# A change to a kernel

A Trainium2 kernel in raw Bass. Each change is traced through the code before it is run; then its result is given, and at the end why.

## The inputs

From the reference program:

~~~python
D_MODEL = 1024
BATCH = 1
SEQ = 1024
DEPTH = 1
CHUNK = 64
CONV_DIM = 512
CONV_WIDTH = 31
SB_HEADS = 8
SB_HEAD_DIM = 64
SB_DIM = SB_HEADS * SB_HEAD_DIM
Q_BLOCK = 128
N_BRANCH = 2
PEER_HEADS = 8
PEER_KEY_DIM = 256
PEER_HALF = PEER_KEY_DIM // 2
N_KEYS = 128
N_EXPERTS = N_KEYS * N_KEYS
PEER_TOPK = 16
TOKEN_BLOCK = 128
LN_EPS = 1e-5
DEEPNORM_ALPHA = (2.0 * DEPTH) ** 0.25
DEEPNORM_BETA = (8.0 * DEPTH) ** -0.25
COL_CONV = 0
COL_Q = COL_CONV + 2 * CONV_DIM
COL_K = COL_Q + SB_DIM
COL_V = COL_K + SB_DIM
COL_GATE = COL_V + SB_DIM
IN_COLS = COL_GATE + N_BRANCH * D_MODEL
kernel_name = "hybrid_conv_stickbreak_peer_deepnorm"
_drawn_inputs = setup_inputs
def setup_inputs(seed: int = 0) -> dict:
    key = jax.random.key(seed)
    ks = jax.random.split(key, 24)
    L, D = DEPTH, D_MODEL
    f32 = jnp.float32
    nrm = lambda k, shape, s: jax.random.normal(k, shape, f32) * s
    x = jax.random.normal(ks[0], (BATCH, SEQ, D), f32)
    w_in = nrm(ks[1], (L, D, IN_COLS), D ** -0.5)
    col_scale = jnp.ones((IN_COLS,), f32).at[COL_V:COL_GATE].set(DEEPNORM_BETA)
    w_in = w_in * col_scale
    b_in = nrm(ks[2], (L, IN_COLS), 0.02)
    conv_w_dw = nrm(ks[3], (L, CONV_WIDTH, CONV_DIM), CONV_WIDTH ** -0.5)
    conv_b_dw = nrm(ks[4], (L, CONV_DIM), 0.02)
    conv_ln_g = 1.0 + nrm(ks[5], (L, CONV_DIM), 0.02)
    conv_ln_b = nrm(ks[6], (L, CONV_DIM), 0.02)
    conv_w_pw2 = nrm(ks[7], (L, CONV_DIM, D), DEEPNORM_BETA * CONV_DIM ** -0.5)
    conv_b_pw2 = nrm(ks[8], (L, D), 0.02)
    sb_w_o = nrm(ks[9], (L, SB_DIM, D), DEEPNORM_BETA * SB_DIM ** -0.5)
    w_out = nrm(ks[10], (L, D, D), DEEPNORM_BETA * D ** -0.5)
    b_out = nrm(ks[11], (L, D), 0.02)
    ln1_g = 1.0 + nrm(ks[12], (L, D), 0.02)
    ln1_b = nrm(ks[13], (L, D), 0.02)
    peer_w_q = nrm(ks[14], (L, D, PEER_HEADS * PEER_KEY_DIM), D ** -0.5)
    peer_keys_1 = nrm(ks[15], (L, PEER_HEADS, N_KEYS, PEER_HALF), PEER_HALF ** -0.5)
    peer_keys_2 = nrm(ks[16], (L, PEER_HEADS, N_KEYS, PEER_HALF), PEER_HALF ** -0.5)
    peer_u = nrm(ks[17], (L, N_EXPERTS, D), D ** -0.5)
    peer_v = nrm(ks[18], (L, N_EXPERTS, D), DEEPNORM_BETA)
    ln2_g = 1.0 + nrm(ks[19], (L, D), 0.02)
    ln2_b = nrm(ks[20], (L, D), 0.02)
    return {"x": x, "w_in": w_in, "b_in": b_in,
            "conv_w_dw": conv_w_dw, "conv_b_dw": conv_b_dw,
            "conv_ln_g": conv_ln_g, "conv_ln_b": conv_ln_b,
            "conv_w_pw2": conv_w_pw2, "conv_b_pw2": conv_b_pw2,
            "sb_w_o": sb_w_o, "w_out": w_out, "b_out": b_out,
            "ln1_g": ln1_g, "ln1_b": ln1_b,
            "peer_w_q": peer_w_q, "peer_keys_1": peer_keys_1, "peer_keys_2": peer_keys_2,
            "peer_u": peer_u, "peer_v": peer_v,
            "ln2_g": ln2_g, "ln2_b": ln2_b}
def setup_inputs(seed=0):
    import zlib
    import numpy as np
    out = dict(_drawn_inputs(seed))
    spreads = {}
    factors = {'b_in': 3.204,
     'conv_b_dw': 3.484,
     'conv_ln_g': 4.199,
     'conv_ln_b': 4.323,
     'conv_b_pw2': 2.834,
     'ln2_g': 2.836,
     'ln2_b': 2.949}
    for name, (base, spread) in spreads.items():
        noise = np.random.default_rng([zlib.crc32(name.encode()), seed]).standard_normal(out[name].shape)
        drawn = base * np.exp(spread * noise) if base else spread * noise
        out[name] = __import__('jax').numpy.asarray(drawn.astype(out[name].dtype))
    for name, factor in factors.items():
        out[name] = (out[name] * factor).astype(out[name].dtype)
    return out
~~~

## The kernel

This version passes the check below. Parts that the changes do not touch are left out, as marked.

~~~python
import math
from contextlib import ExitStack
import concourse.bass as bass
from concourse import mybir
F32 = mybir.dt.float32
F32R = mybir.dt.float32r
BF16 = mybir.dt.bfloat16
U32 = mybir.dt.uint32
ALU = mybir.AluOpType
ACT = mybir.ActivationFunctionType
AX_X = mybir.AxisListType.X
P = 128
D = 1024
S = 1024
KD = D // P
NB = S // P
HALF = 512
# ... lines 18 to 20 left out
PAD = TAPS - 1
HEADS = 8
DH = 64
PAIRS = HEADS // 2
PH = 8
NKEY = 128
# ... lines 27 to 32 left out
BLK = 4
QUAD = 32
# ... lines 35 to 56 left out
UNITS = [(p, b) for p in range(PAIRS) for b in range(BLK, NB)]
NU = len(UNITS)
GROUP = 4
TURNS = NB * PH
# ... lines 61 to 70 left out
def width(n):
    return (NB - UNITS[n][1]) * P
# ... lines 73 to 105 left out
def build(nc, xT_d, x_d, w_proj_d, w_v_d, w_mix_d, w_out_d, slabs_d, uv_d, cols_d, bv_d,
          b_out_d, ln1_g_d, ln1_b_d, ln2_g_d, ln2_b_d, out_d):
    ctx = ExitStack()
    with ctx:
# ... lines 110 to 193 left out
        kq_late = at(24, 2, NB, P)
# ... lines 195 to 203 left out
        ln2_b_bc = at(188, D)
        pre2 = at(192, D)
        onehot = at(196, TOPK, 2 * TOPK)
        onehot_row = at(196, HALF)
        cand = at(198, TOPK, TOPK)
        diag = at(199, DIAGS, QUAD)
# ... lines 210 to 214 left out
        two_eyes = at(203.5, 2 * P)
        ident = two_eyes[:, 0:P]
        quad_eye = at(204.5, QUAD)
# ... lines 218 to 241 left out
        ps = ctx.enter_context(nc.psum_tensor("ps", [P, 8, HALF], F32))
# ... lines 243 to 320 left out
        odd_copied = sem("odd_copied")
        merged = sem("merged")
# ... lines 323 to 326 left out
        out_ready = sem("out_ready")
# ... lines 328 to 330 left out
        stored = sem("stored")
# ... lines 332 to 366 left out
        def row_of(pb):
            return ((pb + BLK) % NB) * P
        @block.sync
        def _(sp_eng):
# ... lines 371 to 387 left out
            def load_conv(c, j):
# ... lines 389 to 392 left out
                src = w_proj_d[2 * c + j, :, :].rearrange("p (a b) -> p a b", b=HALF)
                sp_eng.dma_start(kT[:, 2 * j:2 * j + 2, 0:HALF], src).then_inc(wconv_in[j], 16)
# ... lines 395 to 416 left out
            sp_eng.dma_start(x_in[0], x_d[row_of(0):row_of(0) + P, :]).then_inc(x_loaded, 16)
# ... lines 418 to 425 left out
            def load_x(pb):
                sp_eng.wait_ge(x1_ready, pb)
                sp_eng.dma_start(x_in[pb // BLK], x_d[row_of(pb):row_of(pb) + P, :]).then_inc(x_loaded, 16)
            def store_out(pb):
                sp_eng.wait_ge(out_ready, pb + 1)
                sp_eng.dma_start(out_d[row_of(pb):row_of(pb) + P, :], pre2).then_inc(stored, 16)
            def load_w_late(m):
                if m >= 2:
                    sp_eng.wait_ge(branch_late, m - 1)
                sp_eng.dma_start(w_mix_late[m % 2], w_mix_d[m, :, :]).then_inc(wgate_in[m % 2], 16)
            def load_part(i):
                if i >= 4:
                    sp_eng.wait_ge(part_done, i - 3)
                if i < 2 * PAIRS:
                    src = w_proj_d[(3 * CC + i) if i < PAIRS else (2 * CC + i - PAIRS), :, :]
                else:
                    k = 2 * (i - 2 * PAIRS)
                    src = w_v_d[:, k:k + 2, :]
                sp_eng.dma_start(w_part[i % 4], src).then_inc(w_part_in[i % 4], 16)
            def load_xT_late(p):
                sp_eng.wait_ge(z_late, 2 * BLK * (p + 1))
                sp_eng.dma_start(xT_late[:, 2 * p:2 * p + 2, :], xT_d[:, 2 * p:2 * p + 2, 1, :]).then_inc(xT_in[p], 16)
            def load_wout_late(q):
                sp_eng.dma_start(w_out_late[q], w_out_d[:, 2 * q:2 * q + 2, :]).then_inc(w_part_in[q], 16)
            load_slab(0)
            load_x(1)
            load_slab(1)
            load_slab(2)
            load_x(2)
            load_x(3)
            load_slab(3)
            sp_eng.wait_ge(wout_done, BLK)
            sp_eng.dma_start(ln2_g_bc, ln2_g_d.partition_broadcast(P)).then_inc(rows2_in, 16)
            sp_eng.dma_start(ln2_b_bc, ln2_b_d.partition_broadcast(P)).then_inc(rows2_in, 16)
            for i in range(4, LATE_SLAB):
                if i - 4 < 2 * (CC - 1):
                    load_conv((i - 2) // 2, 1 - i % 2)
                load_slab(i)
            sp_eng.wait_ge(y_read, 1)
            load_part(0)
            sp_eng.wait_ge(score_psum, LATE_SLAB)
            for i in range(1, 4):
                load_part(i)
            sp_eng.wait_ge(conv_late_done, CC)
            sp_eng.dma_start(bv_bc, bv_d.partition_broadcast(P)).then_inc(bv_late_in, 16)
            store_out(0)
            for i in range(4, PARTS):
                load_part(i)
            load_xT_late(0)
            store_out(1)
            for p in range(1, PAIRS):
                load_xT_late(p)
            last_unit = PAIRS * BLK - 1
            sp_eng.wait_ge(att_late_done, 2 * last_unit + 2)
            sp_eng.wait_ge(turned_late, 4 * last_unit + 2)
            load_w_late(0)
            sp_eng.wait_ge(turned_late, 4 * last_unit + 4)
            sp_eng.wait_ge(y_read, 2)
            load_w_late(1)
            sp_eng.wait_ge(values_late, 2 * last_unit + 2)
            load_wout_late(0)
            load_w_late(2)
            sp_eng.wait_ge(idx_ready, START + 3 * PH)
            sp_eng.dma_start(x_in[1], x_d[row_of(BLK):row_of(BLK) + P, :]).then_inc(x_loaded, 16)
            sp_eng.dma_start(b_out_bc[1], b_out_d.partition_broadcast(P)).then_inc(rows_late_in, 16)
            sp_eng.dma_start(ln1_g_bc[1], ln1_g_d.partition_broadcast(P)).then_inc(rows_late_in, 16)
            sp_eng.dma_start(ln1_b_bc[1], ln1_b_d.partition_broadcast(P)).then_inc(rows_late_in, 16)
            load_w_late(3)
            load_w_late(4)
            store_out(2)
            load_w_late(5)
            load_w_late(6)
            load_w_late(7)
            sp_eng.wait_ge(branch_late, KD - 1)
            load_wout_late(1)
            sp_eng.wait_ge(gate_late_psum, 2 * KD)
            load_wout_late(2)
            load_wout_late(3)
            load_x(BLK + 1)
            load_x(BLK + 2)
            sp_eng.wait_ge(wout_done, BLK + 3)
            load_slab(LATE_SLAB)
            load_x(BLK + 3)
            load_slab(LATE_SLAB + 1)
            load_slab(LATE_SLAB + 2)
# ... lines 511 to 519 stand in the diff
                pool.sem_inc(s, START)
            for j in range(CC):
                pool.memset(conv_in[:, j, HALF:HALF + PAD], 0.0).then_inc(pad_ready, 1)
            pool.memset(mean_w[1], 1.0 / CONV).then_inc(consts, 1)
            pool.memset(zeros[:, :], 0.0).then_inc(consts, 1)
            pool.memset(two_eyes, 0.0).then_inc(pool_step, 1)
            pool.memset(quad_eye, 0.0).then_inc(pool_step, 1)
            pool.iota(iota_i[:, :], pattern=[[1, TOPK]], base=0, channel_multiplier=0).then_inc(consts, 1)
            def ones_where(tile, n, base):
                return pool.affine_select(out=tile, in_=tile, compare_op=ALU.not_equal, fill=1.0, base=base,
                                          pattern=[[-1, n]], channel_multiplier=1)
            pool.wait_ge(pool_step, 2)
            for r in range(P // QUAD):
                last = ones_where(quad_eye, QUAD, -r * QUAD)
                if r < 3:
                    last.then_inc(pool_step, 1)
                    pool.wait_ge(pool_step, 3 + r)
            last.then_inc(consts, 1)
            ones_where(two_eyes[:, 0:P], P, 0).then_inc(consts, 1)
            ones_where(two_eyes[:, P:2 * P], P, 0).then_inc(consts, 1)
            pool.wait_ge(v_read, BLK)
            pool.memset(starts[:, P:HALF], 0.0).then_inc(starts_ready, 1)
            pool.tensor_copy(starts[:, 0:P], ident).then_inc(starts_ready, 1)
            for k in range(2):
                pool.memset(stick[:, k, 0:1], 0.0).then_inc(stick_zero, 1)
            with pool.Fori(0, TURNS) as t:
                wait_alone(pool, idx_ready, START + t + 1, consts)
                for s in range(TOPK):
                    if s % RING == 0:
                        pool.tensor_copy(idx_now[:, s:s + RING],
                                         idx_f[:, s:s + RING]).then_inc(idx_copied, 1)
                        wait_alone(pool, idx_copied, START + t * 2 + (s // RING + 1), consts)
                    wait_alone(pool, expert_used[s % RING], START + t * 2 + s // RING, consts)
                    pool.indirect_dma_start(
                        out=ring[:, s % RING, :], out_offset=None, in_=uv_d,
                        in_offset=bass.IndirectOffsetOnAxis(ap=idx_now[:, s:s + 1], axis=0),
                    ).then_inc(gathered[s % RING], 16)
        @block.tensor
        def _(pe):
            pe.wait_ge(consts, 6)
            with pe.Fori(0, 4) as it:
                for j in range(4):
                    pe.wait_ge(w1_split, it * 4 + j + 1)
                    pe.wait_ge(psum_read[j], START + it)
                    for k in range(KD):
                        if j == 0:
                            pe.wait_ge(x_split, k + 1)
                        last = split_products(ps[:, 2 * j + 1, :], (w1_hi_r[:, j, k, :], w1_lo_r[:, j, k, :]),
                                              (x_hi_r[:, k, :], x_lo_r[:, k, :]), k == 0, k == KD - 1)
                    last.then_inc(proj_done, 1)
            def value_block(b):
                j = b % 4
                if j % 2 == 1:
                    pe.wait_ge(psum_read[j // 2], START + CC)
                for k in range(KD):
                    if b == BLK:
                        pe.wait_ge(wv_split, k + 1)
                    ts = slice(j * P, (j + 1) * P)
                    last = split_products(ps[:, j, :], (x_hi_r[:, k, ts], x_lo_r[:, k, ts]),
                                          (wv_hi_r[:, k, :], wv_lo_r[:, k, :]), k == 0, k == KD - 1)
                last.then_inc(v_done, 1)
            def conv_mean(h, bank):
                for c in range(CC):
                    last = nc.tensor.matmul(ps[:, bank, :], mean_w[h], conv_h[h][:, c, :], start=(c == 0), stop=(c == CC - 1))
                last.then_inc(mean_done, 1)
            def conv_var(h, bank):
                for c in range(CC):
                    pe.wait_ge(squared, CC * (1 - h) + c + 1)
                    last = nc.tensor.matmul(ps[:, bank, :], mean_w[h], conv_sq[h][:, c, :], start=(c == 0), stop=(c == CC - 1))
                last.then_inc(var_done, 1)
            for b in range(BLK, NB):
                value_block(b)
            pe.wait_ge(psum_read[2], START + CC)
            pe.wait_ge(psum_read[3], START + CC)
            def scores_of(n):
                p, b = UNITS[n]
                w = width(n)
                if n == 0:
                    pe.wait_ge(v_read, 2)
                else:
                    pe.wait_ge(beta_done, 2 * n)
                for hd in range(2):
                    r = slice(hd * DH, (hd + 1) * DH)
                    last = nc.tensor.matmul(ps[:, hd, 0:w], q_early[r, p, (b - BLK) * P:(b - BLK + 1) * P],
                                            kT[r, p, b * P:S], start=True, stop=True, skip_group_check=True)
# ... lines 605 to 617 left out
            def values_of(n):
# ... lines 619 to 626 left out
                for m in range(NB - b):
                    for hd in range(2):
                        r = slice(hd * DH, (hd + 1) * DH)
                        last = nc.tensor.matmul(ps[r, 4 + p % 2, (b - BLK) * P:(b - BLK + 1) * P],
                                                v_block(b + m)[:, p * P + hd * DH:p * P + (hd + 1) * DH],
                                                att_kq[:, 2 * (n % 2) + hd, m * P:(m + 1) * P],
                                                start=(m == 0), stop=(b + m == NB - 1), skip_group_check=True)
                last.then_inc(av_done, 1)
            def gate_group(n):
# ... lines 636 to 639 left out
                for k in range(KD):
                    ws = slice(g * D + k * P, g * D + (k + 1) * P)
# ... lines 642 to 662 left out
            for m in range(KD):
# ... lines 664 to 666 left out
                for y, src in ((0, conv_h[1]), (1, q_early)):
                    for k in range(CC):
                        o = y * HALF + k * P
                        last = nc.tensor.matmul(ps[:, 2 * (m % 3) + y, :], w_branch[:, m % 4, o:o + P],
                                                src[:, k, :], start=(k == 0), stop=(k == CC - 1))
# ... lines 672 to 686 left out
                        last = nc.tensor.matmul(ps[:, bank + h, :], mixT[c][:, j, k, :],
                                                w[:, h * HALF:(h + 1) * HALF],
                                                start=(k == 0), stop=(k == KD - 1))
                if k1 == KD:
                    last.then_inc(wout_done, 1)
            def transposes(pb):
                c, j = pb // BLK, pb % BLK
                bank = (4, 4, 6, 4)[j] if c == 0 else 4 + 2 * (j % 2)
                pe.wait_ge(x1_ready, BLK if pb == 2 else pb + 1)
                if pb == 3:
                    pe.wait_ge(x1T_ready, 2)
                for k in range(KD):
                    last = nc.tensor.transpose(ps_flat[:, bank * HALF + k * P:bank * HALF + (k + 1) * P],
                                               x1[c][:, j, k * P:(k + 1) * P], ident)
                last.then_inc(x1T_psum, 1)
            def queries_block(i):
                c, _ = SLABS[i]
                pe.wait_ge(slab_in, 16 * (i + 1))
                pe.wait_ge(x1T_ready, 1 if c == 0 else BLK + 3)
                if c == 1:
                    pe.wait_ge(score_ready, i)
                w = slab[c][:, 0:KD * 2 * P].rearrange("p (a b) -> p a b", b=2 * P)
                for half in range(2):
                    for k in range(KD):
                        last = nc.tensor.matmul(ps[:, 4, half * P:(half + 1) * P], w[:, k, half * P:(half + 1) * P],
                                                x1T[:, 0, k, :], start=(k == 0), stop=(k == KD - 1))
                last.then_inc(q_psum, 2)
            def queries_chunk(i, half, k0, k1):
                c, _ = SLABS[i]
                j0, j1 = slab_blocks(i)
                if k0 == 0:
                    pe.wait_ge(slab_in, 16 * (i + 1))
                    pe.wait_ge(x1T_ready, BLK * (c + 1))
                    pe.wait_ge(score_ready, i)
                w = slab[c][:, 0:KD * 2 * P].rearrange("p (a b) -> p a b", b=2 * P)
                for k in range(k0, k1):
                    last = nc.tensor.matmul(ps[:, 4 + half, j0 * P:j1 * P], w[:, k, half * P:(half + 1) * P],
                                            x1T[:, j0:j1, k, :], start=(k == 0), stop=(k == KD - 1))
                if k1 == KD:
                    last.then_inc(q_psum, 1)
            def scores(i):
                c, _ = SLABS[i]
                j0, j1 = slab_blocks(i)
                pe.wait_ge(q_ready, 2 * i + 2)
                if i >= 1:
                    pe.wait_ge(score_ready, i)
                if ALONE <= i < LATE_SLAB:
                    pe.wait_ge(glu_late_done, (i - ALONE) // 2 + 1)
                keys = slab[c][:, KD * 2 * P:KD * 2 * P + 2 * NKEY]
                for j in range(j0, j1):
                    for half in range(2):
                        if slab_alone(i):
                            q, out = qT_block[:, half, :], ps[:, 5, half * P:(half + 1) * P]
                        else:
                            o = (j % 2) * 2 * P + half * P
                            q, out = qT_chunk[c][:, half, j * P:(j + 1) * P], ps[:, 6 + j // 2, o:o + P]
                        last = nc.tensor.matmul(out, q, keys[:, half * P:(half + 1) * P], start=True, stop=True,
                                                skip_group_check=True)
                last.then_inc(score_psum, 1)
            def experts(t, g):
                pe.wait_ge(diag_ready, t * TOPK + 2 * g + 2)
                for turn in range(4):
                    s, h = 2 * g + turn // 2, turn % 2
                    cs = slice(D + h * HALF, D + (h + 1) * HALF)
                    for r in range(P // QUAD):
                        out = (r + turn) % 4 * QUAD
                        rows = slice(r * QUAD, (r + 1) * QUAD)
                        last = nc.tensor.matmul(ps[out:out + QUAD, y_bank(t // PH) + turn, :], diag[rows, s % DIAGS, :],
                                                ring[rows, s % RING, cs], start=False, stop=False, skip_group_check=True)
                    if h == 1:
                        last.then_inc(expert_used[s % RING], 1)
            def clear_y(pb):
                if pb <= BLK and pb >= 1:
                    pe.wait_ge(y_read, pb)
                if pb == BLK + 1:
                    pe.wait_ge(score_ready, len(SLABS))
                if pb > BLK + 1:
                    pe.wait_ge(y_read, pb - 1)
                for bank in range(4):
                    nc.tensor.matmul(ps[:, y_bank(pb) + bank, :], zeros[:, 0:P], zeros[:, :], start=True, stop=True,
# ... lines 767 to 777 stand in the diff
                    pe.wait_ge(w_part_in[i % 4], (i // 4 + 1) * 16)
                    if i == 0:
                        pe.wait_ge(xT_part_in, 16)
                        pe.wait_ge(score_ready, LATE_SLAB)
                    if i >= 2:
                        pe.wait_ge(part_read, i - 1)
                w = w_part[i % 4].rearrange("p (a b) -> p a b", b=P)
                for k in range(k0, k1):
                    last = nc.tensor.matmul(ps[:, 4 + i % 2, :], w[:, k, :], xT_part[:, k, :],
                                            start=(k == 0), stop=(k == KD - 1))
                if k1 == KD:
                    last.then_inc(part_done, 1)
            def part_values(k):
                i = 2 * PAIRS + k // 2
                if k % 2 == 0:
                    pe.wait_ge(w_part_in[i % 4], (i // 4 + 1) * 16)
                w = w_part[i % 4].rearrange("p (a b) -> p a b", b=HALF)
                for b in (2, 3, 0, 1):
                    if k == 0 and b == 2:
                        pe.wait_ge(std_done, 2)
                    if k == 0 and b == 0:
                        pe.wait_ge(part_read, 2 * PAIRS)
                    last = nc.tensor.matmul(ps[:, 4 + b, :], xT_part[:, k, b * P:(b + 1) * P], w[:, k % 2, :],
                                            start=(k == 0), stop=(k == KD - 1))
                if k % 2 == 1:
                    last.then_inc(part_done, 1)
            def late_conv_mean():
                pe.wait_ge(conv_late_done, CC)
                pe.wait_ge(consts, 7)
                pe.wait_ge(score_ready, LATE_SLAB)
                conv_mean(0, 6)
            def late_products(c, i):
                k, g = i % KD, i < KD
                if i == 0:
                    pe.wait_ge(score_ready, ALONE + 2 * c)
                if i == 0 and c == 0:
                    pe.wait_ge(xT_part_in, 16)
                    pe.wait_ge(x1T_ready, BLK)
                if k == 0:
                    pe.wait_ge(wconv_in[int(g)], 16 * (c + 1))
                last = nc.tensor.matmul(ps[:, 6 + int(g), :], w_conv[int(g)][k // CC][:, k % CC, :], xT_part[:, k, :],
                                        start=(k == 0), stop=(k == KD - 1))
                if k == KD - 1:
                    last.then_inc(conv_g_psum if g else conv_a_psum, 1)
            def stick_scores(u, hd):
                p, b = late_unit(u)
                w = (NB - b) * P
                if u == 0 and hd == 0:
                    pe.wait_ge(part_read, 2 * PAIRS)
                    pe.wait_ge(values_read, BLK)
                else:
                    pe.wait_ge(tanh_done, 2 * u + hd)
                r = slice(hd * DH, (hd + 1) * DH)
                for c0 in range(0, w, HALF):
                    c1 = min(c0 + HALF, w)
                    last = nc.tensor.matmul(ps[:, 4 + c0 // HALF, 0:c1 - c0], q_late[r, p, b * P:(b + 1) * P],
                                            kT[r, p, b * P + c0:b * P + c1], start=True, stop=True, skip_group_check=True)
                last.then_inc(z_late, 1)
            def stick_turns(u, hd, g):
                _, b = late_unit(u)
                i = 2 * u + hd
                pe.wait_ge(att_late_done, i + 1)
                if 2 * i + g >= 1:
                    pe.wait_ge(kq_late_done, 2 * i + g)
                for m in range(4 * g, min(4 * g + 4, NB - b)):
                    last = nc.tensor.transpose(ps[:, 6, (m % 4) * P:(m % 4 + 1) * P],
                                               tanh_late[hd][:, m * P:(m + 1) * P], ident)
                last.then_inc(turned_late, 1)
            def stick_values(u, hd):
                p, b = late_unit(u)
                i = 2 * u + hd
                pe.wait_ge(kq_late_done, 2 * i + 2)
                if b == 0 and hd == 0 and p >= 1:
                    pe.wait_ge(heads_out, p)
                r = slice(hd * DH, (hd + 1) * DH)
                for m in range(NB - b):
                    last = nc.tensor.matmul(ps[r, 7, b * P:(b + 1) * P],
                                            v_block(b + m)[:, p * P + hd * DH:p * P + (hd + 1) * DH],
                                            kq_late[:, hd, m, :], start=(m == 0), stop=(b + m == NB - 1),
                                            skip_group_check=True)
# ... lines 858 to 977 left out
            merge(NB - 1)
        @block.scalar
        def _(act):
# ... lines 981 to 1101 left out
            def q_chunk_out(i, half):
                c, _ = SLABS[i]
                j0, j1 = slab_blocks(i)
                act.wait_ge(q_psum, 2 * i + half + 1)
                nc.scalar.activation(qT_chunk[c][:, half, j0 * P:j1 * P], ps[:, 4 + half, j0 * P:j1 * P],
                                     ACT.Copy).then_inc(q_ready, 1)
            def score_out(i):
# ... lines 1109 to 1111 left out
                if c == 1 and j1 > 1:
                    act.wait_ge(x1_ready, NB)
                if j0 == 0:
                    r = c * BLK * PH + h
                    act.wait_ge(idx_ready, START + r)
                    src = ps[:, 5 if slab_alone(i) else 6, 0:2 * NKEY]
                    last = nc.scalar.activation(live, src, ACT.Copy)
# ... lines 1119 to 1126 left out
            def expert_weights(t, g, steps):
# ... lines 1128 to 1134 left out
                for s in (s0, s0 + 1):
                    f = s - DIAGS
                    act.wait_ge(expert_used[f % RING], START + t * 2 + (f // RING + 1 if f >= 0 else 0))
                    nc.scalar.activation(diag[:, s % DIAGS, :], quad_eye, ACT.Copy,
                                         scale=wcol[:, s:s + 1]).then_inc(diag_ready, 1)
            def odd_out(pb):
                for s in (RING - 1, RING - 3):
                    act.wait_ge(expert_used[s], START + (pb + 1) * 2 * PH)
                if pb >= 1:
                    act.wait_ge(stored, pb * 16)
                act.wait_ge(idx_ready, START + min((pb + 1) * PH + 1, TURNS))
                y = y_bank(pb)
                nc.scalar.activation(pre2.rearrange("p (a b) -> p a b", b=HALF), ps[:, y + 1:y + 4:2, :],
                                     ACT.Copy).then_inc(odd_copied, 1)
                nc.scalar.activation(onehot_row, ps[:, y + 2, :], ACT.Copy).then_inc(odd_copied, 1)
# ... lines 1150 to 1170 left out
            def stick_tanh(u, hd):
                _, b = late_unit(u)
                w = (NB - b) * P
# ... lines 1174 to 1186 left out
            def stick_kq(u, hd, g):
                _, b = late_unit(u)
                i = 2 * u + hd
                n = min(4, NB - b - 4 * g) * P
# ... lines 1191 to 1297 left out
            odd_out(NB - 1)
            finish_std(NB - 1)
        @block.vector
        def _(dve):
# ... lines 1302 to 1319 left out
            def conv_tap(steps, c, k):
                tap = c * TAPS + C_CW + k
                src = conv_in[:, c, PAD - k:PAD - k + HALF]
                out = conv_h[1][:, c, :]
                if k == 0:
                    ins = nc.vector.tensor_scalar(out, src, cols[:, tap:tap + 1], cols[:, C_CB + c:C_CB + c + 1],
                                                  ALU.mult, ALU.add)
                else:
                    ins = nc.vector.scalar_tensor_tensor(out=out, in0=src, scalar=cols[:, tap:tap + 1], in1=out,
                                                         op0=ALU.mult, op1=ALU.add)
# ... lines 1330 to 1333 left out
            def glu(c):
# ... lines 1335 to 1337 left out
                nc.vector.scalar_tensor_tensor(out=conv_in[:, c, 0:HALF], in0=ps[:, a0 + 1, :],
                                               scalar=cols[:, C_A + c:C_A + c + 1], in1=glu_gate[:, c, :], op0=ALU.add,
# ... lines 1340 to 1346 left out
            def value_out(b):
# ... lines 1348 to 1350 left out
                nc.vector.tensor_tensor(v_early[:, b - BLK, :], ps[:, b % 4, :], bv_early, ALU.add).then_inc(v_read, 1)
            def split_gates(m):
                for g in range(2):
                    gs = slice(g * D, (g + 1) * D)
# ... lines 1355 to 1394 left out
            value_out(NB - 1)
            def break_stick(n, hd):
                w = width(n)
                dve.wait_ge(rest_done, 2 * n + hd + 1)
                nc.vector.tensor_tensor_scan(stick[:, hd, 1:w], rest[:, hd, 0:w - 1], starts[:, 0:w - 1], 0.0,
                                             ALU.mult, ALU.add).then_inc(stick_done, 1)
# ... lines 1401 to 1421 left out
            def mix(m):
# ... lines 1423 to 1427 left out
                nc.vector.scalar_tensor_tensor(out=gate_a, in0=ps[:, bank, :].rearrange("p (b t) -> p b t", t=P),
                                               scalar=cols[:, m + C_PW:m + C_PW + 1], in1=gate_a, op0=ALU.add, op1=ALU.mult)
# ... lines 1430 to 1432 left out
                nc.vector.tensor_tensor(gate_a, gate_a, gate_b, ALU.add).then_inc(mixed, 1)
# ... lines 1434 to 1439 left out
                nc.vector.bn_aggr(mv[:, :], stats[:, :, :].rearrange("p a b -> p (a b)")).then_inc(var_ready, 1)
            def norm_scale(tile, steps, std_ready, turn):
                dve.wait_ge(std_ready, turn + 1)
                steps.link(nc.vector.reciprocal(rstd[:, :], std[:, :]))
                steps.link(nc.vector.tensor_scalar(tile, tile, mv[:, 0:1], rstd[:, 0:1], ALU.subtract, ALU.mult))
            def x1_pre(pb):
                c, j = pb // BLK, pb % BLK
                bank = 6 if c == 0 else 4 + 2 * (j % 2)
                steps = Steps(dve, ln1_step, pb * 5)
                dve.wait_ge(wout_done, pb + 1)
                dve.wait_ge(x_loaded, (pb + 1) * 16)
                nc.vector.scalar_tensor_tensor(out=x_in[c], in0=x_in[c], scalar=ALPHA,
                                               in1=ps_flat[:, bank * HALF:(bank + 2) * HALF],
                                               op0=ALU.mult, op1=ALU.add).then_inc(pre_read, 1)
                dve.wait_ge(pre_read, pb + 1)
                steps.link(nc.vector.tensor_tensor(x_in[c], x_in[c], b_out_bc[c], ALU.add))
                norm_stats(x_in[c], steps, var1_ready)
                assert steps.n == 2
            def x1_norm(pb):
                c, j = pb // BLK, pb % BLK
                steps = Steps(dve, ln1_step, pb * 5 + 2)
                norm_scale(x_in[c], steps, std1_ready, pb)
                steps.link(nc.vector.tensor_tensor(x_in[c], x_in[c], ln1_g_bc[c], ALU.mult))
                nc.vector.tensor_tensor(x1[c][:, j, :], x_in[c], ln1_b_bc[c], ALU.add).then_inc(x1_ready, 1)
                assert steps.n == 3
            def x1_block(pb):
                x1_pre(pb)
                x1_norm(pb)
            dve.wait_ge(consts, 6)
            nc.vector.tensor_copy(iota16[:, :], iota_i[:, :]).then_inc(iota_ready, 1)
            dve.wait_ge(iota_ready, 1)
            def score_of(r):
                b, h = r // PH % BLK, head_of(r)
                return live if b == 0 else store[:, b - 1, h, :]
            def topk_half(steps, r, half, k):
                s_half = score_of(r)[:, half * NKEY:(half + 1) * NKEY]
                top = top_v[:, half, 8 * k:8 * k + 8]
                steps.link(nc.vector.max(top, s_half))
                steps.link(nc.vector.max_index(top_i[:, half, 8 * k:8 * k + 8], top, s_half))
                if k == 0:
                    steps.link(nc.vector.match_replace(s_half, top, s_half, NEG))
            def topk_pairs(steps, r, k):
                cf = cand.rearrange("p a b -> p (a b)")
                top = top_s[:, 8 * k:8 * k + 8]
                if k == 0:
                    steps.link(nc.vector.tensor_tensor(cand, top_v[:, 0, :].unsqueeze(2).to_broadcast([P, TOPK, TOPK]),
                                                       top_v[:, 1, :].unsqueeze(1).to_broadcast([P, TOPK, TOPK]), ALU.add))
                steps.link(nc.vector.max(top, cf))
                steps.link(nc.vector.max_index(pos[:, 8 * k:8 * k + 8], top, cf))
                if k == 0:
                    steps.link(nc.vector.match_replace(cf, top, cf, NEG))
                if k == 1:
                    nc.vector.tensor_scalar(soft, top_s[:, :], top_s[:, 0:1], None, ALU.subtract).then_inc(shifted, 1)
            def expert_index(steps, r, k):
                oh = onehot.rearrange("p k (a j) -> p k a j", a=2)
                if k == 0:
                    nc.vector.tensor_scalar(top_i[:, 0, :], top_i[:, 0, :], 7, None, ALU.logical_shift_left)
                    nc.vector.tensor_scalar(pos_ab[:, :, 0], pos[:, :], 4, None, ALU.logical_shift_right)
                    steps.link(nc.vector.tensor_scalar(pos_ab[:, :, 1], pos[:, :], 15, None, ALU.bitwise_and))
                    steps.link(nc.vector.tensor_tensor(
                        oh, pos_ab[:, :, :].unsqueeze(3).to_broadcast([P, TOPK, 2, TOPK]),
                        iota16[:, :].unsqueeze(1).unsqueeze(1).to_broadcast([P, TOPK, 2, TOPK]), ALU.is_equal))
                if k == 1:
                    steps.link(nc.vector.tensor_tensor(
                        oh, oh, top_i[:, :, :].unsqueeze(1).to_broadcast([P, TOPK, 2, TOPK]), ALU.mult))
                    dve.wait_ge(idx_copied, START + r * 2)
                    nc.vector.tensor_reduce(idx_f, onehot, AX_X, ALU.add).then_inc(idx_ready, 1)
            def softmax(r):
                dve.wait_ge(exp_ready, r + 1)
                nc.vector.reciprocal(rden[:, :], den[:, :]).then_inc(soft_step, 1)
                dve.wait_ge(soft_step, r + 1)
                nc.vector.tensor_scalar(gates[:, r % (BLK * PH), :], soft, rden[:, 0:1], None,
                                        ALU.mult).then_inc(gates_ready, 1)
            def dots(t, g):
                c, j = t // (BLK * PH), t // PH % BLK
                for s in range(2 * g, 2 * g + 2):
                    dve.wait_ge(gathered[s % RING], (t * 2 + (s // RING + 1)) * 16)
                    last = nc.vector.scalar_tensor_tensor(
                        out=ring[:, s % RING, 0:D], in0=x1[c][:, j, :], scalar=1.0, in1=ring[:, s % RING, 0:D],
                        op0=ALU.mult, op1=ALU.mult, accum_out=hcol[:, s:s + 1])
                last.then_inc(dots_done, 1)
            def y_out(pb):
                c, j = pb // BLK, pb % BLK
                dve.wait_ge(merged, pb + 1)
                nc.vector.scalar_tensor_tensor(out=pre2, in0=x1[c][:, j, :], scalar=ALPHA, in1=ps_flat[:, y_bank(pb) * HALF:(y_bank(pb) + 2) * HALF],
                                               op0=ALU.mult, op1=ALU.add).then_inc(y_read, 1)
            def finish(pb, part):
                if part == 0:
                    dve.wait_ge(y_read, pb + 1)
                    norm_stats(pre2, Steps(dve, ln2_step, pb * 4), var2_ready)
                if part == 1:
# ... lines 1531 to 1538 stand in the diff
                dve.wait_ge(conv_a_psum, c + 1)
                if c == 0:
                    nc.vector.memset(mean_w[0], 1.0 / CONV).then_inc(consts, 1)
                dve.wait_ge(glu_gate_ready, c + 1)
                nc.vector.scalar_tensor_tensor(out=conv_in_late[:, 0:HALF], in0=ps[:, 6, :], scalar=cols[:, C_A + c:C_A + c + 1],
                                               in1=glu_late, op0=ALU.add, op1=ALU.mult).then_inc(glu_late_done, 1)
                nc.vector.tensor_copy(conv_in_late[:, HALF:HALF + PAD], pads[c]).then_inc(tap_late_step, 1)
                dve.wait_ge(tap_late_step, c * TAPS + 1)
            def late_tap(i):
                c, k = divmod(i, TAPS)
                tap = C_CW + c * TAPS + k
                src, out = conv_in_late[:, PAD - k:PAD - k + HALF], conv_h[0][:, c, :]
                if k == 0:
                    ins = nc.vector.tensor_scalar(out, src, cols[:, tap:tap + 1], cols[:, C_CB + c:C_CB + c + 1],
                                                  ALU.mult, ALU.add)
                else:
                    ins = nc.vector.scalar_tensor_tensor(out=out, in0=src, scalar=cols[:, tap:tap + 1], in1=out,
                                                         op0=ALU.mult, op1=ALU.add)
                if k == TAPS - 1:
                    ins.then_inc(conv_late_done, 1)
                else:
                    ins.then_inc(tap_late_step, 1)
                    dve.wait_ge(tap_late_step, c * TAPS + k + 2)
            def values_out(b):
                if b == 0:
                    dve.wait_ge(part_done, PARTS)
                    dve.wait_ge(bv_late_in, 16)
                nc.vector.tensor_tensor(v_late[:, b, :], ps[:, 4 + b, :], bv_bc, ALU.add).then_inc(values_read, 1)
            def late_starts():
                nc.vector.memset(starts_late[:, P:S], 0.0)
                nc.vector.memset(stick_late[:, 0:1], 0.0)
                nc.vector.tensor_copy(starts_late[:, 0:P], ident).then_inc(starts_late_step, 1)
                dve.wait_ge(starts_late_step, 1)
            def late_stick(u, hd):
                _, b = late_unit(u)
                w = (NB - b) * P
                i = 2 * u + hd
                dve.wait_ge(rest_late_done, i + 1)
                if i >= 1:
                    dve.wait_ge(att_late_done, i)
                nc.vector.tensor_tensor_scan(stick_late[:, 1:w], rest_late[:, hd, 0:w - 1], starts_late[:, 0:w - 1], 0.0,
                                             ALU.mult, ALU.add).then_inc(stick_late_done, 1)
                dve.wait_ge(stick_late_done, i + 1)
                nc.vector.scalar_tensor_tensor(out=tanh_late[hd][:, 0:w], in0=tanh_late[hd][:, 0:w], scalar=1.0,
                                               in1=stick_late[:, 0:w], op0=ALU.add, op1=ALU.mult).then_inc(att_late_done, 1)
            def late_mixed(m):
                dve.wait_ge(gate_late_ready, 2 * m + 2)
                dve.wait_ge(branch_late, m + 1)
                nc.vector.scalar_tensor_tensor(out=gate_late[:, 0, :], in0=ps[:, 6, :], scalar=cols[:, m + C_PW:m + C_PW + 1],
                                               in1=gate_late[:, 0, :], op0=ALU.add, op1=ALU.mult)
                nc.vector.tensor_tensor(gate_late[:, 1, :], ps[:, 7, :], gate_late[:, 1, :],
                                        ALU.mult).then_inc(mix_late_step, 1)
                dve.wait_ge(mix_late_step, m + 1)
                nc.vector.tensor_tensor(mixT[1][:, :, m, :], gate_late[:, 0, :].rearrange("p (b t) -> p b t", t=P),
                                        gate_late[:, 1, :].rearrange("p (b t) -> p b t", t=P),
                                        ALU.add).then_inc(mixed_late, 1)
            def beside(t, g):
                G = t * STEPS + g
                c, odd = divmod(t - 1, 2)
                if 0 <= c < CC and odd == 0 and g == 6:
                    late_glu(c)
                c, o = divmod(G - PH - STEPS + 1, 2 * STEPS)
                if 0 <= c < CC and 0 <= o < 2 * STEPS - 1:
                    for i in range(o * TAPS // 15, (o + 1) * TAPS // 15):
                        late_tap(c * TAPS + i)
                if t == 10 and 1 <= g < 1 + CC:
                    if g == 1:
                        dve.wait_ge(mean_done, 2)
                    conv_centre_one(0, 6, g - 1)
                if t == 11 and g == 0:
                    conv_rstd(0)
                if t == 11 and 1 <= g < 1 + CC:
                    conv_scale_one(0, g - 1)
                if G == PART0 + 24:
                    for b in range(BLK):
                        values_out(b)
                if G == ATT0:
                    late_starts()
                for u in range(PAIRS * BLK):
                    for hd in range(2):
# ... lines 1619 to 1631 left out
            def pick(r, part, steps):
                k = part % 2
                if part == 0:
                    dve.wait_ge(score_ready, slab_of(r) + 1)
                if part < 4:
                    topk_half(steps, r, part // 2, k)
                elif part < 6:
# ... lines 1639 to 1644 left out
            for part in range(8):
                pick(0, part, steps)
# ... lines 1647 to 1674 left out
            y_out(NB - 1)
            for part in range(4):
                finish(NB - 1, part)
# ... lines 1678 to 1726 left out
~~~

## The check

Each version is built for the chip and then run in the instruction-level simulator with its race detector on. The run must end, and the outputs must be finite and agree with the reference within bounds. A version can fail by a data race, a semaphore race, a deadlock, NaN or inf, wrong values, a read of memory that it has not written, or a refusal by the build. The simulator fills memory that was never written with NaN and refuses most reads of bytes that still belong to an earlier tile.

## Change 1, to the kernel above

~~~diff
--- before.py
+++ after.py
@@ -511,9 +511,13 @@
             store_out(3)
             for i in range(LATE_SLAB + 3, len(SLABS)):
                 load_slab(i)
-            for pb in range(BLK, NB):
+            for pb in range(BLK, NB - 1):
                 store_out(pb)
-            sp_eng.wait_ge(stored, 16 * NB)
+            for half in range(2):
+                hs = slice(half * HALF, (half + 1) * HALF)
+                sp_eng.wait_ge(out_ready, NB + half)
+                sp_eng.dma_start(out_d[row_of(NB - 1):row_of(NB - 1) + P, hs], pre2[:, hs]).then_inc(stored, 16)
+            sp_eng.wait_ge(stored, 16 * (NB + 1))
         @block.gpsimd
         def _(pool):
             for s in psum_read + expert_used + [idx_ready, idx_copied]:
@@ -767,11 +771,17 @@
                                      skip_group_check=True)
             def merge(pb):
                 y = y_bank(pb)
-                pe.wait_ge(odd_copied, 2 * pb + 2)
                 for turn, part, start in ((1, pre2[:, 0:HALF], True), (3, pre2[:, HALF:2 * HALF], False),
                                           (2, onehot_row, False)):
-                    last = nc.tensor.matmul(ps[:, y + turn % 2, :], two_eyes[:, turn * QUAD:turn * QUAD + P], part,
-                                            start=start, stop=False, skip_group_check=True)
+                    if turn == 1:
+                        pe.wait_ge(odd_copied, 2 * pb + 1)
+                    if turn == 2:
+                        pe.wait_ge(odd_copied, 2 * pb + 2)
+                    for r in range(P // QUAD):
+                        src = (r + turn) % 4 * QUAD
+                        rows, out = slice(src, src + QUAD), slice(r * QUAD, (r + 1) * QUAD)
+                        last = nc.tensor.matmul(ps[out, y + turn % 2, :], quad_eye[rows, :], part[rows, :], start=start,
+                                                stop=False, skip_group_check=True)
                 last.then_inc(merged, 1)
             def part_columns(i, k0, k1):
                 if k0 == 0:
@@ -1531,8 +1541,12 @@
                     norm_scale(pre2, Steps(dve, ln2_step, pb * 4 + 1), std2_ready, pb)
                 if part == 2:
                     Steps(dve, ln2_step, pb * 4 + 3).link(nc.vector.tensor_tensor(pre2, pre2, ln2_g_bc, ALU.mult))
-                if part == 3:
+                if part == 3 and pb + 1 < NB:
                     nc.vector.tensor_tensor(pre2, pre2, ln2_b_bc, ALU.add).then_inc(out_ready, 1)
+                if part == 3 and pb + 1 == NB:
+                    for half in range(2):
+                        hs = slice(half * HALF, (half + 1) * HALF)
+                        nc.vector.tensor_tensor(pre2[:, hs], pre2[:, hs], ln2_b_bc[:, hs], ALU.add).then_inc(out_ready, 1)
             def late_glu(c):
                 if c >= 1:
                     dve.wait_ge(conv_late_done, c)
~~~

### Trace

1. The diff, in order.
   - Sync queue: the last block's store splits into two column halves of `pre2`. It waits on `out_ready` at `NB + half`, and the final wait on `stored` becomes 16·9 = 144.
   - PE `merge`: three K=128 matmuls with `two_eyes` become twelve K=32, M=32 matmuls with `quad_eye`. They touch banks y and y+1. The one wait on `odd_copied` becomes two, at 2·pb+1 and 2·pb+2.
   - DVE `finish` part 3: for the last block the add of `ln2_b_bc` splits into halves, each incrementing `out_ready`.

2. Store counts. Blocks 0 to 6 each add one to `out_ready`, giving 7. Block 7 adds one per half, giving 8 and then 9. The queue waits for 8, then 9. Does the first store read columns the vector engine still writes? It reads columns 0:512 after 8, while the second add writes 512:1024, so the bytes are disjoint. `stored` gets seven increments of 16 (0 to 3 earlier, 4 to 6 in the loop) and two more: 9·16 = 144. The final wait asks for the whole total, so two DMAs in flight on one semaphore do no harm there.

3. Is another wait on `stored` upset? `odd_out(7)` waits for 112, which is stores 0 to 6. The two new increments need `out_ready` at 8, which follows `merged` at 8, which follows `odd_out(7)`. They cannot fill that count early. Both half adds follow the part 2 multiply; its `Steps(...).link` is the same step that stood before the whole add. The body of `Steps` is not printed, but it covers all of `pre2` as it did. The DRAM slices cover 0:512 and 512:1024 of rows `row_of(7)`, the whole block.

4. Values of the new merge. The old stationary slice `two_eyes[:, turn*32:turn*32+128]` has a one where (p − turn·32) mod 128 equals i, so output row i receives part row (i + 32·turn) mod 128. In the new code, output quadrant r takes rows of quadrant (r+turn)%4 through a 32×32 identity. With turn 1, r=0: source rows 32:64 go to output 0:32. With r=3: source quadrant 0 goes to 96:128. Turn 3, r=0 takes 96:128; turn 2, r=1 takes 96:128. The permutations agree, and they undo the placement `out = (r + turn) % 4 * QUAD` in `experts`.

5. Is `quad_eye` an identity in every quadrant when PE reads it? `ones_where(quad_eye, QUAD, -r * QUAD)` for r = 0..3 fills where p − 32r − j = 0. The fourth pass increments `consts`. PE starts at `consts` 6: mean_w, zeros, iota, quad_eye and both halves of two_eyes make exactly six before the later vector increment. ScalarE only reads `quad_eye` afterwards in printed lines. Operands are fp32 [32,32] and [32,512], starting at partitions 0/32/64/96, with output [32,512] in one bank. That is the form `experts` uses.

6. Accumulation bits. The Trainium skill's PSUM page says a first matmul clears the bits of its bank on the quadrants it writes. Turn 1 with `start=True` touches quadrant r only, so r=1 does not clear quadrant 0. Turn 3 adds to bank y+1 with set bits. Turn 2 adds to bank y, where the expert sums have set bits. The numbers are right if the writes land in order.

7. The split wait. ScalarE copies banks y+1 and y+3 into `pre2` and increments `odd_copied`, then copies bank y+2 into `onehot_row` and increments again. At 2·pb+1 the first copy is complete, so writing bank y+1 and reading `pre2` are ordered. The second copy may still read bank y+2 while PE writes y+1, a different bank. Turn 2 waits for 2·pb+2 before reading `onehot_row`. `merged` sits on the last matmul, and matmuls complete in program order, so `y_out` is covered.

8. Row tiles. Turn 1 issues these (row tile, output quadrant) pairs into bank y+1: (1,0), (2,1), (3,2), (0,3). Turn 3 issues into the same bank: (3,0), (0,1), (1,2), (2,3). Quadrant 0 is written by row tile 1 and then by row tile 3, only four instructions later. Does anything separate them? Waits exist only under `if turn == 1` and `if turn == 2`; none stands before turn 3. The PSUM page of the Trainium skill states that two TensorE writes from different row tiles of one tiling mode into one bank × quadrant raise a collision, at four or more fp32 columns; here there are 512. Queue order does not help, since small tiles run concurrently.

9. Does `experts` have the same pattern? There bank y+turn receives quadrant (r+turn)%4 always from row tile r. For turn 1, quadrant 0 always comes from row tile 3. Four row tiles share a bank but never a quadrant. `scores_of` puts the two 64-row tiles in banks 0 and 1, and `stick_scores` waits on `tanh_done` between heads. So printed passing code does not supply this case. The old merge used all 128 rows and had no distinct row tiles.

10. Turn 2 on bank y: quadrant 0 was last written by row tile 0 in `experts`. `odd_out` waits on `expert_used` for ring slots `RING - 1` and `RING - 3` before copying, and PE waits on that copy, so those writes are over. Only turns 1 and 3 meet.

11. Weighing. The store split, the counts, the permutation and the flags hold. What remains is bank y+1, written quadrant by quadrant from two different row tiles with no wait, in all eight merges. If the detector follows the bank rule for row tiles, the first merge is reported as a PSUM conflict. If it takes TensorE writes as ordered by their queue, the sums are right and the version passes. The forecast is a data race, with real room for a pass.

Verdict before the run: it fails with a data race (chance of passing: 38 in 100).

### Result

The version failed with a data race.

~~~text
PsumBankConflict: PSUM bank conflict (core 0): PE WRITE(ps) and the earlier PE WRITE(ps) both use PSUM bank 1, partitions 0-31, and nothing orders them: the earlier instruction is PE instruction #2535 and engine PE is only synchronized with PE instructions through #2534. PSUM collision: two Tensor Engine matmuls from different row tiles (stationary operands at SBUF partitions 32 and 96, tiling mode 32x32) write the same PSUM bank quadrant (partitions 0-31 and 0-31) without ordering. The PE array runs different row tiles of one tiling mode concurrently; on trn2 this is NRT error 1004 (PSUM_COLLISION) at 4 or more fp32 columns per matmul and silently wrong sums at 1-2 columns.
Prior Instruction I-3075 :  PE Matmult wait:S[odd_copied]>=1 out=[dt.float32@ps_set+512:[[4096, 32], [1, 512]]] in=[dt.float32@arena_high_set+917504:[[27904, 32], [1, 512]], dt.float32@arena_high_set+920704:[[27904, 32], [1, 32]]] start_tensor_calc=True stop_tensor_calc=False tile_size=(32, 32) tile_position=(32, 0) 
Current Instruction I-3079 :  PE Matmult out=[dt.float32@ps_set+512:[[4096, 32], [1, 512]]] in=[dt.float32@arena_high_set+2703872:[[27904, 32], [1, 512]], dt.float32@arena_high_set+2706560:[[27904, 32], [1, 32]]] start_tensor_calc=False stop_tensor_calc=False tile_size=(32, 32) tile_position=(96, 0) 
~~~

## Trying a fix

Step 8 found it: instruction I-3075 (turn 1, row tile 32) and I-3079 (turn 3, row tile 96) write bank 1, partitions 0-31, unordered. Turn 3 needs a PE completion wait; `odd_copied` cannot supply it, and the part rows fix the row tiles.

~~~diff
--- before.py
+++ after.py
@@ -321,4 +321,5 @@
         odd_copied = sem("odd_copied")
         merged = sem("merged")
+        merge_turn = sem("merge_turn")
         y_read = sem("y_read")
         ln2_step = sem("ln2_step")
@@ -776,4 +777,6 @@
                     if turn == 1:
                         pe.wait_ge(odd_copied, 2 * pb + 1)
+                    if turn == 3:
+                        pe.wait_ge(merge_turn, pb + 1)
                     if turn == 2:
                         pe.wait_ge(odd_copied, 2 * pb + 2)
@@ -783,4 +786,6 @@
                         last = nc.tensor.matmul(ps[out, y + turn % 2, :], quad_eye[rows, :], part[rows, :], start=start,
                                                 stop=False, skip_group_check=True)
+                    if turn == 1:
+                        last.then_inc(merge_turn, 1)
                 last.then_inc(merged, 1)
             def part_columns(i, k0, k1):
~~~

Matmuls complete in order, so `merge_turn` at `pb + 1` covers all four turn 1 writes before turn 3. Each merge adds one, giving 1 to 8. Turn 2 uses bank `y`, whose expert writes finish before `odd_copied`. `merged` keeps its counts. The risks are one more semaphore beside an unprinted total, and a fault in the split store or the early `odd_copied` wait that the stop at the first merge hid. Both retrace cleanly, so a pass is likely. Chance of passing: 90 in 100.

The patched version passed the check.

The pass confirms that `merge_turn` orders turn 3 behind turn 1 in every merge, and that the first fault hid no second one. It cures the fault; the patched version was not run on a chip. It gives up the overlap of turn 3 with turn 1, and turn 2, which needs no such order, stays queued behind the wait. The split store and both waits on `odd_copied` are kept. The printed code shows no other place to mend.

## Why change 1 failed

The deciding rule stands in both the message and the Trainium skill's PSUM page: two TensorE writes from different row tiles of one tiling mode into one bank × quadrant collide unless ordered, and queue order does not order them. The older merge used all 128 rows in each matmul, so it had no distinct row tiles.

A chip would meet this fault: the skill page measured error 1004 for such pairs at four or more fp32 columns, and these write 512. This kernel on a chip: not run.

The trace in hindsight. The forecast was right, and by the real cause: steps 8 and 10 decided it and hold. Recounted: `out_ready` reaches 9, `stored` reaches 9·16 = 144, and `consts` gets its six increments before PE starts. Step 11 left open whether the detector treats TensorE writes as ordered by their queue; the message settles that it does not for different row tiles of one tiling mode. Step 3 leaned on the left-out body of `Steps`, which the patched version also uses there. The split store and split waits of steps 2 and 7 remain in the patched version, which passes.

To carry over. When a full-height matmul is split into row tiles, list the row tile and output quadrant of every matmul per PSUM bank; two different row tiles of one tiling mode on one bank × quadrant need a wait or an explicit drain between them, even on the same TensorE queue.
